# A change to a kernel

A Trainium2 kernel in raw Bass. Each change is traced through the code before it is run; then its result is given, and at the end why.

## The inputs

From the reference program:

~~~python
D_MODEL = 1024
BATCH = 1
SEQ = 256
DEPTH = 2
GRID_W = 64
CTX_LEN = 256
N_EVEN = (DEPTH + 1) // 2
N_ODD = DEPTH // 2
MLA_HEADS = 8
QK_NOPE_DIM = 64
QK_ROPE_DIM = 32
QK_HEAD_DIM = QK_NOPE_DIM + QK_ROPE_DIM
V_HEAD_DIM = 64
Q_LORA_RANK = 384
KV_LORA_RANK = 256
QK_SCALE = QK_HEAD_DIM ** -0.5
ROPE_BASE = 10000.0
BLOCK_Q = 128
CONV_GROUPS = 8
CONV_GROUP_DIM = 64
CONV_DIM = CONV_GROUPS * CONV_GROUP_DIM
CONV_WIDTH = 3
CONV_OFFSET = Q_LORA_RANK + KV_LORA_RANK + QK_ROPE_DIM
IN_PROJ_DIM = CONV_OFFSET + 3 * CONV_DIM
MIX_OUT_DIM = MLA_HEADS * V_HEAD_DIM + CONV_DIM
FOURIER_GROUPS = 4
FOURIER_GROUP_DIM = D_MODEL // FOURIER_GROUPS
D_FF = ((8 * D_MODEL + 3 * 256 - 1) // (3 * 256)) * 256
EPS = 1e-6
POOL_WINDOWS = (2, 4, 8, 16)
POOL_GROUP = 64
POOL_WIDTH = POOL_GROUP * len(POOL_WINDOWS)
ATTN_HEADS = 4
ATTN_HEAD_DIM = 64
ATTN_WIDTH = ATTN_HEADS * ATTN_HEAD_DIM
IDX_HEADS = 8
IDX_DIM = 64
TOPK_MAX = 256
Q_BLOCK = 128
HGRN_HEADS = 4
HGRN_EXPAND = 128
def setup_inputs(seed=0):
    out = dict(first_inputs(seed))
    for name, value in second_inputs(seed + 1).items():
        if name != "x":
            out[name + "_2"] = value
    return out
def setup_inputs(seed=0):
    import zlib
    import numpy as np
    out = dict(_drawn_inputs(seed))
    spreads = {}
    factors = {'ctx': 3.344,
     'norm2_g': 3.248,
     'q_norm_g': 8.0,
     'kv_norm_g': 8.0,
     'q_gain': 8.0,
     'k_gain': 8.0,
     'b_ada_2': 4.918,
     'pool_scale_2': 8.0,
     'hgrn_lb_2': 8.0,
     'hgrn_norm_g_2': 28.252,
     'rel_bias_2': 2.987}
    for name, (base, spread) in spreads.items():
        noise = np.random.default_rng([zlib.crc32(name.encode()), seed]).standard_normal(out[name].shape)
        drawn = base * np.exp(spread * noise) if base else spread * noise
        out[name] = __import__('jax').numpy.asarray(drawn.astype(out[name].dtype))
    for name, factor in factors.items():
        out[name] = (out[name] * factor).astype(out[name].dtype)
    return out
~~~

## The kernel

This version passes the check below. Parts that the changes do not touch are left out, as marked.

~~~python
from contextlib import ExitStack
import numpy as np
import concourse.bass as bass
from concourse import mybir
ALU = mybir.AluOpType
ACT = mybir.ActivationFunctionType
F32 = mybir.dt.float32
AX = mybir.AxisListType.X
P = 128
T = 256
D = 1024
KD = D // P
TT = T // P
FF = 2816
KF = FF // P
DEPTH = 2
MLA_H, NOPE, ROPE, VD = 8, 64, 32, 64
QKD = NOPE + ROPE
QL, KVL = 384, 256
KQ, KKV = QL // P, KVL // P
CONV = 512
KC = CONV // P
QK_SCALE = QKD ** -0.5
AH, IH = 4, 8
TOPK = 64
BUCKETS, MAX_DIST = 32, 128
HH = 4
KEY_MAX = float(np.float32(1.0 - 1e-6))
ALPHA = (2 * DEPTH) ** 0.25
IDX_SCALE = (64 ** -0.5) * (IH ** -0.5)
AT_SCALE = 64 ** -0.5
TAKEN, UNSEEN = -3.3e38, -3.0e38
SUBS = ["mla", "ffn", "fourier", "ffn", "ffn", "mix", "ffn", "ffn", "mix", "ffn"]
FIRST2 = 4
RAW = 4
MODC = 3 * D
ADA_N = MODC // P
FIRST_GATE = 2 * D // P
FIRST_N = FIRST_GATE // 2
BY_PE = (1, 3, 5, 7)
BY_DVE = (0, 2, 4, 6)
ADA_SLOTS = 3
ADA_BEFORE_CONTEXT, ADA_BEFORE_KEYS, ADA_AFTER_KEYS = 2, 15, 9
ADA_IN_MLA, ADA_IN_FFN = ADA_N - FIRST_GATE + ADA_N, 2 * ADA_N
ADA_PER_RESULT = [3, 3, 3, 3, 3, 3, 0, 0]
ADA_PER_UNIT = [0, 0] + [(ADA_IN_FFN - 18) * (n + 1) // (KF - 2) - (ADA_IN_FFN - 18) * n // (KF - 2) for n in range(KF - 2)]
SLOTS = 3
SLOT = 4096
NBANK = 3
HF, HQ, QI, KI, AQ, AK, HG = 0, 4, 8, 12, 13, 15, 17
NPROJ = 21
LEVELS = [64, 32, 16, 8, 4]
LEVEL_STEPS = 2 + len(LEVELS)
HEAD_ORDER = [0, 2, 1, 3]
VC, NVEC = {}, 0
for _name, _n in (("norm_g", 32), ("q_norm", 3), ("kv_norm", 2), ("q_gain", 2), ("conv", 12), ("ln_g", 48),
                  ("ln_b", 48), ("pool_scale", 4), ("lb", 8), ("hgrn_norm", 8)):
    VC[_name] = NVEC
    NVEC += _n
FIRST_PHASE = {"mla": "in_a", "ffn": "w13", "fourier": "dft", "mix": "qi"}
class Phase:
    def __init__(self, name, src, nb, cols, first, unit0, per):
        self.name, self.src, self.nb, self.cols, self.first = name, src, nb, cols, first
        self.unit0, self.per = unit0, per
def build(nc, I, out, stop=10, dbg=None):
    subs = SUBS[:stop]
    with ExitStack() as ctx:
        def sb(name, shape):
            return ctx.enter_context(nc.sbuf_tensor(name, shape, F32))
        def sem(name):
            return ctx.enter_context(nc.semaphore(name))
        ring = [sb(f"ring{i}", [P, SLOT]) for i in range(SLOTS)]
        ada_ring = [sb(f"ada_ring{i}", [P, D]) for i in range(ADA_SLOTS)]
        crow = sb("crow", [P, 2, D])
        sums = sb("sums", [P, 3, 24])
        sums_ctx = sb("sums_ctx", [P, 16])
        x = sb("x", [P, KD, T])
        xc = sb("xc", [P, KD, T])
        sq = sb("sq", [P, KD, T])
        h = sb("h", [P, KD, T])
        big = sb("big", [P, 24, T])
        proj = sb("proj", [P, 24, T])
        rec = sb("rec", [P, 16, T])
        tok = sb("tok", [P, TT, 1024])
        att = sb("att", [P, 8, T])
        yab = sb("yab", [P, 4, T])
        sil = sb("sil", [P, 2, T])
        sd = sb("sd", [P, T])
        rstd = sb("rstd", [P, T])
        bias = sb("bias", [P, AH, TT, T])
        cols = sb("cols", [P, 3, KD])
        csil = sb("csil", [P, 3, KD])
        ada_b = sb("ada_b", [P, 10, 24])
        mod = sb("mod", [P, 24])
# ... lines 95 to 106 left out
        lin = [ctx.enter_context(nc.psum_tensor(f"lin{i}", [P, 512], F32)) for i in range(NBANK)]
        pstat = ctx.enter_context(nc.psum_tensor("pstat", [P, 512], F32))
        pa = [ctx.enter_context(nc.psum_tensor(f"small_ps{i}", [P, 512], F32)) for i in range(4)]
        keys_second = [pstat, pstat, pa[0], pa[1]]
        bias_rows = nc.dram_tensor("bias_rows", [AH, P * 512 + 512], F32, kind="Internal").ap()
# ... lines 112 to 216 left out
        def nth(eng, s, times=1):
            key = (str(eng.engine), s.num)
            followed[key] = followed.get(key, 0) + times * (16 if s.num in by_dma else 1)
            return followed[key]
        by_dma = {x.num for x in (s_bias_dma, s_bias_rows_dma, s_cols_dma, s_ctx_dma, s_result_dma, s_tables_dma, s_x_dma,
                                      s_crow_dma, s_crow2_dma)}
        phases, takes, unit0, unit_end = [], [], {}, []
        count = {"a": 0, "d": 0}
        def phase(s, name, src, nb, width, units, taker):
            first = phases[-1].first + phases[-1].nb if phases else 0
            phases.append(Phase((s, name), src, nb, width, first, len(takes), units // nb))
            unit_end.extend(len(takes) + (b + 1) * (units // nb) for b in range(nb))
            unit0[s, name] = len(takes)
            for _ in range(units):
                count[taker] += 1
                takes.append((taker, count[taker]))
        nf = nm = 0
        for s, kind in enumerate(subs):
            if kind == "mla":
                phase(s, "in_a", I["w_in_a"], 1, 4096, 3, "a")
# ... lines 237 to 243 left out
            elif kind == "fourier":
                phase(s, "dft", I["dft"], 1, 2048, 12, "a")
                phase(s, "wf", I["w_f"], 2, 4096, 8, "d")
            elif kind == "ffn":
                phase(s, "w13", I["w13"][nf], KF // 2, 4096, KF, "d")
                phase(s, "w2", I["w2"][nf], KD, FF, KD, "d")
                nf += 1
# ... lines 251 to 263 left out
        def blocks(eng, ph):
            whole = ph.nb // SLOTS if ph.nb >= 2 * SLOTS else 0
            if whole:
                with eng.Fori(0, whole) as i:
                    for j in range(SLOTS):
                        yield i, j
            for b in range(whole * SLOTS, ph.nb):
                yield b // SLOTS, b % SLOTS
        def taken(u):
            who, n = takes[u]
            return (s_taken_by_act if who == "a" else s_taken_by_dve), n
# ... lines 275 to 285 left out
        def q_square(n):
            at = n % 2 * 384
            return att[:].rearrange("p a b -> p (a b)")[:, at:at + 384].rearrange("p (h d) -> p h d", d=QKD)
        def k_square(j):
            return att[:, 4 + 2 * (j % 2):6 + 2 * (j % 2)].rearrange("p a b -> p (a b)").rearrange("p (h d) -> p h d", d=NOPE)
        def k_tok(j):
            at = j % 2 * MLA_H * QKD
            return rec[:, 8:16].rearrange("p a b -> p (a b)")[:, at:at + MLA_H * QKD].rearrange("p (h d) -> p h d", d=QKD)
        def attention_p(n):
            return sq[:, 2 * (n % 3):2 * (n % 3) + 2]
        def attention_p_turned(n):
            return att[:, 2 * (n % 2):2 * (n % 2) + 2]
        def folded(s):
            return s < len(subs) and (s in (1, 3) or s > FIRST2)
        def folds_before(s):
            return sum(folded(n) for n in range(s))
        def tiles_scaled(s):
            return KD * (2 + sum(n and (folded(n) or n < FIRST2) for n in range(s + 1)))
# ... lines 304 to 307 left out
        def raw_shift(r, c):
            return small[:, 48 + 2 * r + c:49 + 2 * r + c]
        def raw_pair(r):
            return rec[:, 12 + 2 * (r % 2):14 + 2 * (r % 2)]
        def first_weights(n):
            place = (big[:, 0:8], big[:, 8:16], big[:, 16:24], proj[:, 0:8], proj[:, 8:16], proj[:, 16:24],
                     h[:], rec[:, 0:8])[n]
            return place.rearrange("p a b -> p (a b)")
        def first_rows(i):
            return bias[0:2, 2 + i].rearrange("p a b -> p (a b)")
# ... lines 318 to 332 left out
            def load(ph, i, j):
                n, slot = ph.first + j, (ph.first + j) % SLOTS
                if not isinstance(i, int):
                    sp.wait_ge(s_unit, i * SLOTS * ph.per + (ph.unit0 + (j + 1 - SLOTS) * ph.per))
                elif i * SLOTS + n >= SLOTS:
                    sp.wait_ge(s_unit, unit_end[i * SLOTS + n - SLOTS])
                sp.dma_start(ring[slot][:, 0:ph.cols], ph.src[i * SLOTS + j]).then_inc(s_weights[slot], 16)
# ... lines 340 to 368 left out
        def _(pool):
            pool.memset(ones[:], 1.0).then_inc(s_fills, 1)
            pool.memset(eps[:, 0:1], 1e-6).then_inc(s_fills, 1)
            pool.memset(eps[:, 1:2], 1e-5).then_inc(s_fills, 1)
            pool.wait_ge(s_ada_first_dma[FIRST_N - 1], 16)
            for n in range(ADA_N * len(subs) - FIRST_GATE):
                if n >= ADA_SLOTS:
                    pool.wait_ge(s_ada_used, n - ADA_SLOTS + 1)
                pool.dma_start(ada_ring[n % ADA_SLOTS][:], I["ada"][n]).then_inc(s_ada_dma[n % ADA_SLOTS], 16)
        @block.scalar
        def _(act):
            A = nc.scalar.activation
            def take(u, pairs):
                act.wait_ge(s_unit, (u) + 1)
                for dst, lo, hi, p0, p1 in pairs:
                    src = lin[u % NBANK][p0:p1, lo:hi]
                    if len(dst.shape) == 3:
                        src = src.rearrange("p (a b) -> p a b", a=dst.shape[1])
                    ins = A(dst, src, ACT.Copy)
                ins.then_inc(s_taken_by_act, 1)
# ... lines 389 to 396 left out
            def bias_rows_out():
                for a in range(AH):
                    act.wait_ge(s_bias_row_summed, nth(act, s_bias_row_summed))
                    rows = tok[:].rearrange("p a b -> p (a b)")[:, a * 512:(a + 1) * 512]
                    A(rows, pa[a][:], ACT.Copy).then_inc(s_bias_row_taken, 1)
            def bias_rows_stored():
                act.wait_ge(s_bias_row_taken, nth(act, s_bias_row_taken, AH))
                for a in range(AH):
                    rows = tok[:].rearrange("p a b -> p (a b)")[:, a * 512:(a + 1) * 512]
                    act.dma_start(bias_rows[a, 0:P * 512].rearrange("(p s) -> p s", s=512), rows)\
                       .then_inc(s_bias_rows_dma, 16)
            def deviation(e=0):
                act.wait_ge(s_sums_over_features, nth(act, s_sums_over_features))
                A(sd[:], pstat[:, 0:T], ACT.Sqrt, scale=1.0 / D, bias=eps[:, e:e + 1]).then_inc(s_deviation, 1)
            def squares(dst, src, last_unit=None):
                for k in range(0, KD, 2):
                    if last_unit is not None:
                        act.wait_ge(*taken(last_unit - (KD - 1) + k + 1))
                    A(dst[:, k:k + 2], src[:, k:k + 2], ACT.Square).then_inc(s_squares, 1)
            def col(name, n=0):
                return vec[:, VC[name] + n:VC[name] + n + 1]
            def fold_in(s, before):
                centred = s > FIRST2
                if s < len(subs):
                    act.wait_ge(s_fold_ready, nth(act, s_fold_ready))
                for k in range(0, KD, 2):
                    if centred:
                        act.wait_ge(s_x_centred, nth(act, s_x_centred))
                    for c in (k, k + 1):
                        if not centred:
                            act.wait_ge(*taken(before - (KD - 1) + c))
                        if s < len(subs):
                            A(fold[:, c, 0:T], (xc if centred else x)[:, c], ACT.Copy,
                              scale=fold_gain[:, c:c + 1]).then_inc(s_folded, 1)
                    if not centred or s == len(subs):
                        A(sq[:, k:k + 2], (xc if centred else x)[:, k:k + 2], ACT.Square).then_inc(s_fold_squares, 1)
                if centred and s < len(subs):
                    for k in range(0, KD, 2):
                        A(sq[:, k:k + 2], xc[:, k:k + 2], ACT.Square).then_inc(s_fold_squares, 1)
                deviation(1 if centred else 0)
            def h_from_scaled():
                for k in range(KD):
                    act.wait_ge(s_x_scaled, nth(act, s_x_scaled))
                    A(h[:, k], xc[:, k], ACT.Identity, scale=fold_gain[:, k:k + 1],
                      bias=fold_shift[:, k:k + 1]).then_inc(s_h_ready, 1)
            def mla(s):
                u = unit0[s, "in_a"]
                def latent(u, parts, squared):
                    act.wait_ge(s_unit, u + 1)
                    for dst, lo, hi, gain in parts:
                        src = lin[u % NBANK][:, lo:hi]
                        if len(dst.shape) == 3:
                            src = src.rearrange("p (a b) -> p a b", a=dst.shape[1])
                        A(dst, src, ACT.Copy, scale=gain)
                    n = squared.shape[1]
                    A(squared, lin[u % NBANK][:, 0:n * T].rearrange("p (a b) -> p a b", a=n),
                      ACT.Square).then_inc(s_taken_by_act, 1)
                def gate_values(name, at):
                    for c in range(2):
                        take(unit0[s, name] + c, [(proj[:, at + 2 * c:at + 2 * c + 2], 0, 512, 0, P)])
                def key_squares(j):
                    act.wait_ge(s_keys_made, nth(act, s_keys_made))
                    if j >= 2:
                        act.wait_ge(s_key_sums, j - 1)
                    A(k_square(j), pa[j][:].rearrange("p (h d) -> p h d", d=NOPE), ACT.Square).then_inc(s_key_squares, 1)
                def key_deviation(j):
                    act.wait_ge(s_key_sums, j + 1)
                    A(k_sd[:, 8 * j:8 * j + 8], k_sd[:, 8 * j:8 * j + 8], ACT.Sqrt, scale=1.0 / QKD,
                      bias=eps[:, 0:1]).then_inc(s_key_deviation, 1)
                kh = big[0:QKD, 0:16].rearrange("p (h t) c -> p h (t c)", t=2)
                qh = big[0:QKD, 16:24]
                def place_keys(j):
                    act.wait_ge(s_keys_turned, j + 1)
                    for half in range(2):
                        ins = A(kh[:, 4 * half:4 * half + 4, j * P:j * P + P],
                                (pa[j], keys_second[j])[half][0:QKD].rearrange("p (h c) -> p h c", h=4), ACT.Copy)
                    ins.then_inc(s_keys_placed, 1)
                def place_queries(tt):
                    act.wait_ge(s_queries_turned, tt + 1)
                    for half in range(2):
                        ins = A(qh[:, 4 * half:4 * half + 4, tt * P:tt * P + P],
                                pa[2 * tt + half][0:QKD].rearrange("p (h c) -> p h c", h=4), ACT.Copy, scale=qk_gain)
                    ins.then_inc(s_queries_placed, 1)
# ... lines 480 to 546 left out
            def mix(s):
                l = subs[:s].count("mix")
                um, ug = unit0[s, "mproj"] - 2, unit0[s, "gates"]
                def pair(u, at):
                    take(u, [(proj[:, at:at + 2], 0, 512, 0, P)])
                def index_relu(ns):
                    for n in ns:
                        act.wait_ge(s_index_products, nth(act, s_index_products))
                        if n >= 2:
                            act.wait_ge(s_index_relu_used, nth(act, s_index_relu_used))
                        A(att[:, 2 * (n % 2):2 * (n % 2) + 2],
                          pa[n % 4][:].rearrange("p (a b) -> p a b", a=2), ACT.Relu).then_inc(s_index_relu, 1)
                def by_tokens(u, tt, at):
                    take(u, [(tok[:, tt, at:at + 512], 0, 512, 0, P)])
                def exp_level(n):
                    act.wait_ge(s_exponents, nth(act, s_exponents))
                    A(xc[:, 4:8], xc[:, 0:4], ACT.Exp).then_inc(s_level_exps, 1)
                    if n == 6:
                        A(xc[:, 0:4], xc[:, 0:4], ACT.Exp, scale=-1.0).then_inc(s_level_exps, 1)
                def gate_logits(m):
                    take(ug + m, [(big[:, 2 * m:2 * m + 2], 0, 512, 0, P)])
                def shifted(r, at):
                    act.wait_ge(s_raw_scaled, nth(act, s_raw_scaled))
                    for c in range(2):
                        ins = A(proj[:, at + c], proj[:, at + c], ACT.Identity, bias=raw_shift(r, c))
                    ins.then_inc(s_taken_by_act, 1)
# ... lines 573 to 652 left out
                for m in range(8, 12):
                    act.wait_ge(s_unit, (ug + m) + 1)
                    A(big[:, 2 * m:2 * m + 2], lin[(ug + m) % NBANK][:].rearrange("p (a b) -> p a b", a=2),
                      ACT.Sigmoid).then_inc(s_taken_by_act, 1)
            for s, kind in enumerate(subs):
                before = unit0[s, FIRST_PHASE[kind]] - 1
                if s == 0:
# ... lines 660 to 680 left out
                if kind == "mla":
# ... lines 682 to 689 left out
                    act.wait_ge(s_crow2_dma, nth(act, s_crow2_dma))
                    A(crow[:, 1], crow[:, 1], ACT.Silu).then_inc(s_silu_rows, 1)
                    mla(s)
                if kind == "ffn":
                    u0 = unit0[s, "w13"]
                    for n in range(KF):
                        if n >= 2:
                            act.wait_ge(*taken(u0 + n - 2))
                        if folded(s) and n < RAW:
                            act.wait_ge(s_raw_scaled, nth(act, s_raw_scaled))
                            A(sil[:, n % 2], raw_pair(n)[:, 0], ACT.Silu, bias=raw_shift(n, 0)).then_inc(s_silu, 1)
                            if n == 0:
                                h_from_scaled()
                        else:
                            act.wait_ge(s_unit, (u0 + n) + 1)
                            A(sil[:, n % 2], lin[(u0 + n) % NBANK][:, 0:T], ACT.Silu).then_inc(s_silu, 1)
                if kind == "fourier":
                    u = unit0[s, "dft"]
                    for n in range(8):
                        take(u + n, [(big[:, 2 * n:2 * n + 2], 0, 512, 0, P)])
                    for n in range(4):
                        take(u + 8 + n, [(h[:, 2 * n:2 * n + 2], 0, 512, 0, P)])
                if kind == "mix":
                    mix(s)
            fold_in(len(subs), None)
            for k in range(KD):
                g, b = VC["ln_g"] + 8 * (len(subs) - 1 - FIRST2) + k, VC["ln_b"] + 8 * (len(subs) - 1 - FIRST2) + k
                act.wait_ge(s_x_scaled, nth(act, s_x_scaled))
                A(x[:, k], xc[:, k], ACT.Identity, scale=vec[:, g:g + 1], bias=vec[:, b:b + 1]).then_inc(s_x_new, 1)
        @block.vector
        def _(dve):
            V = nc.vector
            def col(name, n=0):
                return vec[:, VC[name] + n:VC[name] + n + 1]
            ada_blocks = [0]
            def ada(n):
                for _ in range(n):
                    m = ada_blocks[0]
                    ada_blocks[0] += 1
                    if m >= ADA_N * len(subs) - FIRST_GATE:
                        return
                    s, b = divmod(m + FIRST_GATE, ADA_N)
                    if s == FIRST2 and b == 0:
                        dve.wait_ge(s_silu_rows, nth(dve, s_silu_rows))
                    dve.wait_ge(s_ada_dma[m % ADA_SLOTS], (m // ADA_SLOTS + 1) * 16)
                    w = ada_ring[m % ADA_SLOTS][:]
                    V.tensor_tensor_reduce(w, w, crow[:, 0 if s < FIRST2 else 1],
                                           1.0, 0.0, ALU.mult, ALU.add, sums[:, s % 3, b:b + 1]).then_inc(s_ada_used, 1)
            def keep_modulation(s):
                dve.wait_ge(s_ada_used, ADA_N * (s + 1) - FIRST_GATE)
                V.tensor_tensor(ada_b[:, s], sums[:, s % 3], ada_b[:, s], ALU.add).then_inc(s_modulation_kept, 1)
                dve.wait_ge(s_modulation_kept, nth(dve, s_modulation_kept))
            def first_products(groups):
                for n in groups:
                    dve.wait_ge(s_ada_first_dma[n], 16)
                    w = first_weights(n).rearrange("p (m k) -> p m k", m=2)
                    for m in range(2):
                        at = 2 * n + m
                        V.tensor_tensor_reduce(xc[:, 0:4].rearrange("p a b -> p (a b)"), w[:, m], crow[:, 0], 1.0, 0.0,
                                               ALU.mult, ALU.add, sums[:, 0, at:at + 1])
                        V.tensor_tensor_reduce(w[:, m], w[:, m], ctx_row, 1.0, 0.0, ALU.mult, ALU.add,
                                               sums_ctx[:, at:at + 1]).then_inc(s_dve_chain, 1)
                        dve.wait_ge(s_dve_chain, nth(dve, s_dve_chain))
            def first_sums():
                dve.wait_ge(s_first_turned, nth(dve, s_first_turned))
                for c, total in enumerate((sums[:, 0, 0:16], sums_ctx[:])):
                    ps = lin[2][:, c:16:2].rearrange("p (n m) -> p n m", m=2)
                    total = total.rearrange("p (n m) -> p n m", m=2)[:, BY_PE[0]:8:2]
                    ins = V.tensor_copy(total, ps)
                ins.then_inc(s_dve_chain, 1)
                dve.wait_ge(s_dve_chain, nth(dve, s_dve_chain))
            def fold_gains(s):
                dve.wait_ge(s_h_ready, KD * s)
                shift, scale = ada_b[:, s, 0:8], ada_b[:, s, 8:16]
                g = VC["norm_g"] + 8 * s if s < FIRST2 else VC["ln_g"] + 8 * (s - FIRST2 - 1)
                V.scalar_tensor_tensor(fold_gain, scale, 1.0, vec[:, g:g + 8], ALU.add, ALU.mult).then_inc(s_dve_chain, 1)
                if s < FIRST2:
                    V.tensor_copy(fold_shift, shift).then_inc(s_dve_chain, 1)
                else:
                    b = VC["ln_b"] + 8 * (s - FIRST2 - 1)
                    V.tensor_scalar(next_gain, vec[:, g:g + 8], ALPHA, None, ALU.mult)
                    V.tensor_scalar(next_shift, vec[:, b:b + 8], ALPHA, None, ALU.mult)
                    V.scalar_tensor_tensor(fold_shift, scale, 1.0, vec[:, b:b + 8], ALU.add, ALU.mult).then_inc(s_dve_chain, 1)
                    dve.wait_ge(s_dve_chain, nth(dve, s_dve_chain, 2))
                    V.tensor_tensor(fold_shift, fold_shift, shift, ALU.add).then_inc(s_dve_chain, 1)
                dve.wait_ge(s_dve_chain, nth(dve, s_dve_chain, 2 if s < FIRST2 else 1))
                V.tensor_copy(fold[:, :, T:T + 1], fold_shift.unsqueeze(2)).then_inc(s_fold_ready, 1)
            def fold_statistics(s):
                if s > FIRST2:
                    dve.wait_ge(s_mean_sums, nth(dve, s_mean_sums))
                    for k in range(0, KD, 2):
                        ps = pa[2][:, 0:T].unsqueeze(1).broadcast_to([P, 2, T])
                        V.scalar_tensor_tensor(xc[:, k:k + 2], ps, -1.0 / D, x[:, k:k + 2],
                                               ALU.mult, ALU.add).then_inc(s_x_centred, 1)
                    dve.wait_ge(s_x_centred, nth(dve, s_x_centred, 4))
                dve.wait_ge(s_fold_squares, nth(dve, s_fold_squares, 4))
                V.tensor_tensor(sq[:, 0:4], sq[:, 0:4], sq[:, 4:8], ALU.add).then_inc(s_dve_chain, 1)
# ... lines 787 to 789 left out
            def scaled_tiles(s):
                for k in range(KD):
                    V.tensor_tensor(xc[:, k], (xc if s > FIRST2 else x)[:, k], rstd[:], ALU.mult).then_inc(s_x_scaled, 1)
            def next_tiles(s):
                if s > FIRST2:
                    dve.wait_ge(s_x_scaled, tiles_scaled(s))
                    for k in range(KD):
                        V.tensor_scalar(x[:, k], xc[:, k], next_gain[:, k:k + 1], next_shift[:, k:k + 1], ALU.mult, ALU.add)
            def raw_scaled(u, r, dst):
                dve.wait_ge(s_unit, u + 1)
                banks = (lin[u % NBANK], second_bank[r])
                for c in range(2):
                    V.tensor_copy(raw_shift(r, c), banks[c][:, T:T + 1])
                for c in range(2):
                    ins = V.tensor_tensor(dst[:, c], banks[c][:, 0:T], rstd[:], ALU.mult)
                ins.then_inc(s_raw_scaled, 1)
            def modulation(s):
                if folded(s):
                    V.tensor_copy(mod[:, 16:24], ada_b[:, s, 16:24]).then_inc(s_dve_chain, 1)
                    dve.wait_ge(s_dve_chain, nth(dve, s_dve_chain))
                    if s > FIRST2:
                        V.tensor_scalar(mod[:, 16:24], mod[:, 16:24], 1.0, 0.5 if subs[s] == "ffn" else 1.0,
                                        ALU.add, ALU.mult).then_inc(s_dve_chain, 1)
                        dve.wait_ge(s_dve_chain, nth(dve, s_dve_chain))
                    return
                if s:
                    V.tensor_copy(mod[:], ada_b[:, s]).then_inc(s_dve_chain, 1)
                else:
                    V.tensor_tensor(mod[:, 0:16], sums[:, 0, 0:16], ada_b[:, 0, 0:16], ALU.add).then_inc(s_dve_chain, 1)
                dve.wait_ge(s_dve_chain, nth(dve, s_dve_chain))
                scale, gate = mod[:, 8:16], mod[:, 16:24]
                if s < FIRST2:
                    g = vec[:, VC["norm_g"] + 8 * s:VC["norm_g"] + 8 * s + 8]
                    if s == 0:
                        V.tensor_tensor(modc[:], sums_ctx[:], ada_b[:, 0, 0:16], ALU.add).then_inc(s_dve_chain, 1)
                        dve.wait_ge(s_dve_chain, nth(dve, s_dve_chain))
                        V.scalar_tensor_tensor(modc[:, 8:16], modc[:, 8:16], 1.0, g, ALU.add, ALU.mult).then_inc(s_dve_chain, 1)
                        dve.wait_ge(s_dve_chain, nth(dve, s_dve_chain))
                    V.scalar_tensor_tensor(scale, scale, 1.0, g, ALU.add, ALU.mult).then_inc(s_modulation_ready, 1)
                    dve.wait_ge(s_modulation_ready, nth(dve, s_modulation_ready))
                else:
                    V.tensor_scalar(gate, gate, 1.0, 0.5 if subs[s] == "ffn" else 1.0, ALU.add, ALU.mult).then_inc(s_dve_chain, 1)
                    dve.wait_ge(s_dve_chain, nth(dve, s_dve_chain))
                    V.tensor_scalar(scale, scale, 1.0, None, ALU.add).then_inc(s_modulation_ready, 1)
                    dve.wait_ge(s_modulation_ready, nth(dve, s_modulation_ready))
            def make_rstd(dst):
                dve.wait_ge(s_deviation, nth(dve, s_deviation))
                V.reciprocal(dst, sd[:]).then_inc(s_rstd_made, 1)
                dve.wait_ge(s_rstd_made, nth(dve, s_rstd_made))
            def residual(s, name):
                if s + 1 < len(subs):
                    keep_modulation(s + 1)
                if folded(s + 1):
                    fold_gains(s + 1)
                u0 = unit0[s, name]
                for m in range(KD):
                    dve.wait_ge(s_unit, u0 + m + 1)
                    V.scalar_tensor_tensor(x[:, m], lin[(u0 + m) % NBANK][:, 0:T], mod[:, 16 + m:17 + m], x[:, m],
                                           ALU.mult, ALU.add).then_inc(s_taken_by_dve, 1)
                    if s >= FIRST2 and m:
                        dve.wait_ge(*taken(u0 + m))
                        before = x[:, 0] if m == 1 else rstd[:]
                        V.tensor_tensor(rstd[:], before, x[:, m], ALU.add).then_inc(s_tiles_added, 1)
                        dve.wait_ge(s_tiles_added, nth(dve, s_tiles_added))
                    if name == "w2":
                        ada(ADA_PER_RESULT[m])
                dve.wait_ge(*taken(u0 + KD - 1))
            def mla(s):
                u = unit0[s, "in_a"]
                ada(ADA_BEFORE_KEYS - ADA_BEFORE_CONTEXT)
                dve.wait_ge(s_ada_used, ADA_N - FIRST_GATE)
                V.tensor_tensor(mod[:, 16:24], sums[:, 0, 16:24], ada_b[:, 0, 16:24], ALU.add).then_inc(s_dve_chain, 1)
                dve.wait_ge(s_dve_chain, nth(dve, s_dve_chain))
                def rotated(dst, v, tab, spare):
                    t, w = spare
                    V.tensor_tensor(t, v, tab[0], ALU.mult)
                    pairs_of = lambda a: a.rearrange("p n (f o e) -> p n f o e", f=2, o=2)
                    for o in range(2):
                        for f in range(2):
                            ins = V.tensor_tensor(pairs_of(w)[:, :, f, o], pairs_of(v)[:, :, f, 1 - o],
                                                  pairs_of(tab[1])[:, :, f, o], ALU.mult)
                    ins.then_inc(s_dve_chain, 1)
                    dve.wait_ge(s_dve_chain, nth(dve, s_dve_chain))
                    return V.tensor_tensor(dst, t, w, ALU.add)
                spare = [yab[:, i].rearrange("p (n d) -> p n d", d=ROPE) for i in range(2)]
                dve.wait_ge(*taken(u + 4))
                kpe = proj[:, 19, 0:P].rearrange("p (n d) -> p n d", d=ROPE)
                V.tensor_reduce(k_rope_squares, proj[:, 20, 0:P].rearrange("p (n d) -> p n d", d=ROPE), AX, ALU.add)
                rotated(kpe[:, 0:2], kpe[:, 0:2], [rope_tab[:, 1, :, c] for c in range(2)],
                        [v[:, 0:2] for v in spare])
                k_gain = gain_rows.rearrange("p (w c d) -> p w c d", w=2, c=2)[:, 1, 0].unsqueeze(1)
                V.tensor_tensor(kpe[:, 2:4], kpe[:, 2:4], k_gain.broadcast_to([P, 2, ROPE]), ALU.mult).then_inc(s_dve_chain, 1)
                dve.wait_ge(s_dve_chain, nth(dve, s_dve_chain))
                for n in range(4):
                    tt, half = n // 2, n % 2
                    dve.wait_ge(s_query_squares, nth(dve, s_query_squares))
                    at = 8 * tt + 4 * half
                    V.tensor_reduce(q_squares[:, at:at + 4], q_square(n), AX, ALU.add).then_inc(s_query_squares_used, 1)
                    if half:
                        dve.wait_ge(*taken(unit0[s, "uq"] + n))
                        v = q_tok[:, tt, :, NOPE:QKD]
                        tab = [rope_tab[:, 0, tt, c].unsqueeze(1).broadcast_to([P, MLA_H, ROPE]) for c in range(2)]
                        rotated(v, v, tab, spare).then_inc(s_queries_rotated, 1)
                        dve.wait_ge(s_queries_rotated, nth(dve, s_queries_rotated))
                dve.sem_inc(s_rope_tables_used, 1)
                dve.wait_ge(s_latent_deviation, nth(dve, s_latent_deviation))
                V.reciprocal(latent_r, latent_sd).then_inc(s_latent_rstd, 1)
                dve.wait_ge(s_latent_rstd, nth(dve, s_latent_rstd))
                V.tensor_tensor(latent_r2, latent_r, latent_r, ALU.mult).then_inc(s_dve_chain, 1)
                dve.wait_ge(s_dve_chain, nth(dve, s_dve_chain))
                for tt in range(TT):
                    ins = V.tensor_scalar(q_sd[:, 8 * tt:8 * tt + 8], q_squares[:, 8 * tt:8 * tt + 8],
                                          latent_r2[:, tt:tt + 1], None, ALU.mult)
                ins.then_inc(s_query_sums, 1)
                def key_sums(j):
                    dve.wait_ge(s_key_squares, nth(dve, s_key_squares))
                    V.tensor_reduce(k_squares[:, 8 * j:8 * j + 8], k_square(j), AX, ALU.add).then_inc(s_dve_chain, 1)
                    dve.wait_ge(s_dve_chain, nth(dve, s_dve_chain))
                    V.tensor_scalar(k_sd[:, 8 * j:8 * j + 8], k_squares[:, 8 * j:8 * j + 8], latent_r2[:, 2 + j:3 + j],
                                    k_rope_squares[:, j:j + 1], ALU.mult, ALU.add).then_inc(s_key_sums, 1)
# ... lines 910 to 937 left out
                key_normed(3)
                ada(ADA_AFTER_KEYS)
                dve.wait_ge(*taken(unit0[s, "in_c1"] + 1))
                zp = rec[:].rearrange("p a b -> p (a b)")[:, 0:KC * (T + 2)].rearrange("p (k t) -> p k t", k=KC)
# ... lines 942 to 958 left out
                for n in range(2 * MLA_H + 1):
# ... lines 960 to 976 left out
                    if n > 2 and n % 2:
                        ada(1)
                ada(ADA_IN_MLA - ada_blocks[0])
            def mix(s):
                l = subs[:s].count("mix")
                key, run, q_l, k_l = rec[:, 0:4], rec[:, 4:8], rec[:, 8:12], rec[:, 12:16]
                q = proj[:, HQ:HQ + 4]
# ... lines 984 to 1008 left out
                def largest(rounds):
                    for r in rounds:
                        for tt in range(TT):
                            src = sil[:, tt] if r == 0 else work[:, tt]
                            V.max(top8[:, 8 * tt:8 * tt + 8], src).then_inc(s_dve_chain, 1)
                            dve.wait_ge(s_dve_chain, nth(dve, s_dve_chain))
                            V.match_replace(work[:, tt], top8[:, 8 * tt:8 * tt + 8], src, TAKEN).then_inc(s_dve_chain, 1)
                            dve.wait_ge(s_dve_chain, nth(dve, s_dve_chain))
# ... lines 1017 to 1034 left out
                def halves(v, m):
                    return v.rearrange("p a b -> p (a b)").rearrange("p (b r) -> p b r", r=2 * m)
                def exponents(n):
                    d = xc[:, 0:4]
                    if n < 6:
                        m = ([P] + LEVELS)[n]
                        a, e = halves(run, m), halves(d, m)
                        mid = a[:, :, m - 1:m].broadcast_to([P, a.shape[1], m])
                        V.tensor_tensor(e[:, :, 0:m], mid, a[:, :, 0:m], ALU.subtract)
                        V.tensor_tensor(e[:, :, m:2 * m], a[:, :, m:2 * m], mid, ALU.subtract).then_inc(s_exponents, 1)
                    else:
                        a, e = halves(run, 2), halves(d, 2)
                        mid = a[:, :, 1:2].broadcast_to([P, a.shape[1], 4])
                        V.tensor_tensor(e, a, mid, ALU.subtract).then_inc(s_exponents, 1)
# ... lines 1049 to 1169 left out
            for s, kind in enumerate(subs):
# ... lines 1171 to 1176 left out
                    modulation(0)
                    dve.wait_ge(s_x_dma, nth(dve, s_x_dma))
                elif folded(s):
                    fold_statistics(s)
                elif s < FIRST2:
                    make_rstd(rstd[:])
                if folded(s):
                    u0 = unit0[s, FIRST_PHASE[kind]]
                    raw_scaled(u0, 0, raw_pair(0) if kind == "ffn" else proj[:, QI:QI + 2])
                    scaled_tiles(s)
                    if kind == "mix":
                        raw_scaled(u0 + 1, 1, proj[:, QI + 2:QI + 4])
                        next_tiles(s)
                elif s < FIRST2:
                    for k in range(KD):
                        V.scalar_tensor_tensor(xc[:, k], x[:, k], mod[:, 8 + k:9 + k], rstd[:], ALU.mult, ALU.mult)\
                         .then_inc(s_x_scaled, 1)
                else:
                    dve.wait_ge(s_h_ready, KD * (s + 1))
                    V.tensor_scalar(x[:], x[:], ALPHA, None, ALU.mult).then_inc(s_dve_chain, 1)
                    dve.wait_ge(s_dve_chain, nth(dve, s_dve_chain))
                if kind == "mla":
                    ada(ADA_BEFORE_CONTEXT)
                    make_rstd(yab[:, 0])
                    for k in range(KD):
                        V.scalar_tensor_tensor(rec[:, 8 + k], rec[:, 8 + k], modc[:, 8 + k:9 + k], yab[:, 0],
                                               ALU.mult, ALU.mult).then_inc(s_x_scaled, 1)
                    mla(s)
                    residual(s, "wo")
                if kind == "fourier":
                    residual(s, "wf")
                if kind == "ffn":
                    ffn = subs[:s].count("ffn")
                    u0 = unit0[s, "w13"]
                    for n in range(KF):
                        if folded(s) and n < RAW:
                            if n:
                                raw_scaled(u0 + n, n, raw_pair(n))
                            dve.wait_ge(s_raw_scaled, nth(dve, s_raw_scaled))
                            dve.wait_ge(s_silu, ffn * KF + n + 1)
                            V.scalar_tensor_tensor(big[:, n], raw_pair(n)[:, 1], raw_shift(n, 1), sil[:, n % 2],
                                                   ALU.add, ALU.mult).then_inc(s_taken_by_dve, 1)
                            if n == 1:
                                next_tiles(s)
                        else:
                            dve.wait_ge(s_silu, ffn * KF + n + 1)
                            V.tensor_tensor(big[:, n], sil[:, n % 2], lin[(u0 + n) % NBANK][:, T:2 * T],
                                            ALU.mult).then_inc(s_taken_by_dve, 1)
                        ada(ADA_PER_UNIT[n])
                    residual(s, "w2")
                if kind == "mix":
                    mix(s)
                    residual(s, "wout")
                if s + 1 < len(subs):
                    modulation(s + 1)
            fold_statistics(len(subs))
            scaled_tiles(len(subs))
        @block.tensor
        def _(pe):
            mm = nc.tensor.matmul
            def slot_of(ph, i, j):
                n = ph.first + j
                pe.wait_ge(s_weights[n % SLOTS], (i + (n // SLOTS + 1)) * 16)
                return ring[n % SLOTS]
            def bank(u, i=0, per=0):
                if isinstance(i, int):
                    u, i = u + i * per, 0
                    if u >= NBANK:
                        pe.wait_ge(*taken(u - NBANK))
                    return lin[u % NBANK]
                s, n = taken(u - NBANK)
                pe.wait_ge(s, i * per + n)
                return lin[u % NBANK]
            def tile_sum(dst, w, at, nk, rhs, m=P, step=None):
                for k in range(nk):
                    lo = at + k * (step or m)
                    ins = mm(dst, w[:, lo:lo + m], rhs(k), start=k == 0, stop=k == nk - 1)
                return ins
            def over_features(src, nk, dst):
                for k in range(nk):
                    ins = mm(dst, ones[:], src(k), start=k == 0, stop=k == nk - 1)
                return ins
            def squares_summed():
                for k in range(KD):
                    if k % 2 == 0:
                        pe.wait_ge(s_squares, nth(pe, s_squares))
                    ins = mm(pstat[:, 0:T], ones[:], sq[:, k], start=k == 0, stop=k == KD - 1)
                ins.then_inc(s_sums_over_features, 1)
            tiles_folded = [0]
            def fold_tile(k):
                while tiles_folded[0] <= folds_before(s) * KD + k:
                    pe.wait_ge(s_folded, nth(pe, s_folded))
                    tiles_folded[0] += 1
                return fold[:, k]
            def folded_squares_summed():
                pe.wait_ge(s_squares_added, nth(pe, s_squares_added))
                for k in range(2):
                    ins = mm(pstat[:, 0:T], ones[:], sq[:, k], start=k == 0, stop=k == 1)
                ins.then_inc(s_sums_over_features, 1)
            def raw_unit(ph, r):
                w = slot_of(ph, 0, r // 2)
                u = ph.unit0 + r
                b = bank(u)
                for c, dst in enumerate((b, second_bank[raw_number[0]])):
                    ins = tile_sum(dst[:, 0:T + 1], w, (2 * (r % 2) + c) * KD * P, KD, fold_tile)
                ins.then_inc(s_unit, 1)
                raw_number[0] += 1
                if raw_number[0] == 1:
                    folded_squares_summed()
            raw_number = [0]
            tiles_of_h = [0]
            def h_tile(k):
                while tiles_of_h[0] <= s * KD + k:
                    pe.wait_ge(s_h_ready, nth(pe, s_h_ready))
                    tiles_of_h[0] += 1
                return h[:, k]
            tiles_merged = [0]
            def merged_tile(k):
                while tiles_merged[0] <= subs[:s].count("mix") * KD + k:
                    pe.wait_ge(s_branches_merged, nth(pe, s_branches_merged))
                    tiles_merged[0] += 1
                return h[:, k]
            def first_modulation(groups):
                for n in groups:
                    i = BY_PE.index(n)
                    pe.wait_ge(s_ada_first_dma[n], 16)
                    for k in range(KD):
                        ins = mm(lin[i // 2][0:2, i % 2 * T:i % 2 * T + T], csil[:, 0:2, k],
                                 first_weights(n)[:, k * T:(k + 1) * T], start=k == 0, stop=k == KD - 1)
                    if i % 2:
                        ins.then_inc(s_first_rows, 1)
            def first_turned():
                for i in range(len(BY_PE)):
                    if i % 2 == 0:
                        pe.wait_ge(s_first_rows_taken, nth(pe, s_first_rows_taken))
                    for m in range(2):
                        at = i % 2 * T + m * P
                        ins = nc.tensor.transpose(lin[2][:, 4 * i + 2 * m:4 * i + 2 * m + 2],
                                                  first_rows(i // 2)[:, at:at + P], ident[0:2, 0:2])
                ins.then_inc(s_first_turned, 1)
            def project(s, name, rhs):
                ph = by_name[s, name]
                nk = ph.cols // (ph.per * P)
                for i, j in blocks(pe, ph):
                    w = slot_of(ph, i, j)
                    for c in range(ph.per):
                        b = bank(ph.unit0 + j * ph.per + c, i, SLOTS * ph.per)
                        tile_sum(b[:, 0:T], w, c * nk * P, nk, rhs).then_inc(s_unit, 1)
            def pairs(ph, i, j, units, rhs):
                w = slot_of(ph, i, j)
                for c in range(units):
                    b = bank(ph.unit0 + j * ph.per + c, i, SLOTS * ph.per)
                    for g in range(2):
                        ins = tile_sum(b[:, g * T:(g + 1) * T], w, (2 * c + g) * KD * P, KD, rhs)
                    ins.then_inc(s_unit, 1)
            def turn(dst, src):
                return nc.tensor.transpose(dst, src, ident[:])
# ... lines 1334 to 1385 left out
                def turn_keys(j):
                    pe.wait_ge(s_keys_normed, j + 1)
                    if j:
                        pe.wait_ge(s_keys_placed, (0, 1, 1, 2)[j])
                    for half in range(2):
                        for a in range(4):
                            ins = turn((pa[j], keys_second[j])[half][0:QKD, a * P:a * P + P], k_tok(j)[:, 4 * half + a])
                    ins.then_inc(s_keys_turned, 1)
                def turn_queries(tt):
                    pe.wait_ge(s_queries_rotated, tt + 1)
                    pe.wait_ge(s_keys_placed, 4)
                    for half in range(2):
                        for a in range(4):
                            ins = turn(pa[2 * tt + half][0:QKD, a * P:a * P + P], q_tok[:, tt, 4 * half + a])
                    ins.then_inc(s_queries_turned, 1)
# ... lines 1401 to 1409 left out
                def gate_unit(name, c):
                    ph = by_name[s, name]
                    w = slot_of(ph, 0, 0)
                    b = bank(ph.unit0 + c)
                    for g in range(2):
                        ins = tile_sum(b[:, g * T:(g + 1) * T], w, (2 * c + g) * KD * P, KD, lat)
                    ins.then_inc(s_unit, 1)
# ... lines 1417 to 1427 left out
                def logits(n):
                    a, tt = n // 2, n % 2
                    if n >= NBANK:
                        pe.wait_ge(s_row_exp, n - NBANK + 1)
                    q = big[0:QKD, 16 + a, tt * P:tt * P + P]
                    mm(lin[n % NBANK][:], q, kh[:, a], start=True, stop=True).then_inc(s_logits, 1)
# ... lines 1434 to 1497 left out
            def mix(s):
                l = subs[:s].count("mix")
                rhs = h_tile
                pe.wait_ge(s_mixer_tables_dma, 3 * 16)
                um, ug = unit0[s, "mproj"] - 2, unit0[s, "gates"]
                q_l, k_l = rec[:, 8:12], rec[:, 12:16]
                def proj_unit(n):
                    ph = by_name[s, "mproj"]
                    w = slot_of(ph, 0, n // 2 - 1)
                    b = bank(um + n)
                    for c in range(2):
                        ins = tile_sum(b[:, c * T:(c + 1) * T], w, (2 * (n % 2) + c) * KD * P, KD, rhs)
                    ins.then_inc(s_unit, 1)
                def index_products(ns):
                    for n in ns:
                        if n >= 4:
                            pe.wait_ge(s_index_relu, nth(pe, s_index_relu))
                        tt, pair, lo = n // 4, n % 4 // 2, (n % 2) * 64
                        for c in range(2):
                            ins = mm(pa[n % 4][:, c * T:(c + 1) * T],
                                     proj[lo:lo + 64, QI + 2 * pair + c, tt * P:tt * P + P],
                                     proj[lo:lo + 64, KI], start=True, stop=True)
                        ins.then_inc(s_index_products, 1)
                def by_tokens(u, name, tt):
                    w = slot_of(by_name[s, name], 0, 0)
                    b = bank(u)
                    for k in range(KD):
                        ins = mm(b[:], h[:, k, tt * P:tt * P + P], w[:, k * 512:(k + 1) * 512],
                                 start=k == 0, stop=k == KD - 1)
                    ins.then_inc(s_unit, 1)
                def gate_unit(m):
                    w = slot_of(by_name[s, "gates"], m // 2 // SLOTS, m // 2 % SLOTS)
                    b = bank(ug + m)
                    for c in range(2):
                        ins = tile_sum(b[:, c * T:(c + 1) * T], w, (2 * (m % 2) + c) * KD * P, KD, rhs)
                    ins.then_inc(s_unit, 1)
# ... lines 1534 to 1654 left out
            def bias_rows_made():
                pe.wait_ge(s_tables_dma, nth(pe, s_tables_dma, 7))
                for a in range(AH):
                    rb = work[0:BUCKETS].rearrange("p a b -> p (a b)")[:, a * P:(a + 1) * P]
                    mm(pa[a][:], rb, sil[0:BUCKETS].rearrange("p a b -> p (a b)"),
                       start=True, stop=True).then_inc(s_bias_row_summed, 1)
                pe.wait_ge(s_bias_row_taken, nth(pe, s_bias_row_taken, AH))
            pe.wait_ge(s_fills, nth(pe, s_fills, 3))
            for s, kind in enumerate(subs):
                if s == 0:
                    bias_rows_made()
# ... lines 1666 to 1675 left out
                if kind == "fourier":
                    fourier(s)
                    project(s, "wf", lambda k: h[:, k])
                if kind == "ffn":
                    ph = by_name[s, "w13"]
                    raw_number[0] = 0
# ... lines 1682 to 1694 left out
def tables():
# ... lines 1696 to 1711 left out
    S, U = i[:, None], i[None, :]
# ... lines 1713 to 1729 left out
def feature_major(v):
    v = np.asarray(v)
    if v.ndim == 1:
        return v.reshape(-1, P).T
    return v.T.reshape(-1, P, v.shape[0]).transpose(1, 0, 2)
def blocks_of(w, per):
    k, n = w.shape
    return w.reshape(k // P, P, n // (P * per), per, P).transpose(2, 1, 3, 0, 4).reshape(n // (P * per), P, -1)
def rows_in(w):
    return w.reshape(-1, P, w.shape[1]).transpose(1, 0, 2).reshape(P, -1)
def gate_up(a, b):
    k, n = a.shape
    w = np.stack([a.reshape(k, n // P, P), b.reshape(k, n // P, P)], 2).reshape(k, 2 * n)
    return blocks_of(w, 4)
def layout(v):
    L = tables()
    L["x"] = feature_major(v["x"][0])
    L["ctx"] = feature_major(v["ctx"][0])
    L["cols"] = np.stack([feature_major(v["c"][0]), feature_major(v["c_ctx"]), feature_major(v["c_2"][0])], 1)
    ada = np.concatenate([v["ada_w"].reshape(DEPTH, D, 2, MODC).transpose(0, 2, 1, 3).reshape(4, D, MODC),
                          v["w_ada_2"].reshape(DEPTH, D, 3, MODC).transpose(0, 2, 1, 3).reshape(6, D, MODC)])
    rows = ada.transpose(0, 2, 1).reshape(10 * ADA_N, P, D)
    L["ada"] = rows[FIRST_GATE:]
    L["ada_first"] = rows[:FIRST_GATE].reshape(FIRST_N, 2, P, D).transpose(0, 2, 1, 3).reshape(FIRST_N, P, 2 * D)
    L["ada_pe"] = ada[0, :, :2 * D].reshape(KD, P, FIRST_N, T).transpose(2, 1, 0, 3).reshape(FIRST_N, P, 2 * D)[list(BY_PE)]
    L["crow"] = np.broadcast_to(np.stack([v["c"][0], v["c_2"][0]]), (P, 2, D))
    L["crow_ctx"] = np.broadcast_to(v["c_ctx"], (P, D))
# ... lines 1757 to 1804 left out
def kernel(**inputs):
    import concourse.bacc as bacc
    from concourse.bass_utils import run_bass_kernel_spmd
    nc = bacc.Bacc("TRN2", target_bir_lowering=False, num_devices=1)
    laid = layout({k: np.asarray(a) for k, a in inputs.items()})
    I = {k: nc.dram_tensor(f"in_{k}", a.shape, mybir.dt.from_np(a.dtype), kind="ExternalInput").ap()
         for k, a in laid.items()}
    out = nc.dram_tensor("out", (P, KD, T), F32, kind="ExternalOutput").ap()
    build(nc, I, out)
    r = run_bass_kernel_spmd(nc, [{f"in_{k}": a for k, a in laid.items()}], core_ids=[0])
    y = r.results[0]["out"]
    return np.ascontiguousarray(y.transpose(1, 0, 2).reshape(D, T).T[None])
~~~

## The check

Each version is built for the chip and then run in the instruction-level simulator with its race detector on. The run must end, and the outputs must be finite and agree with the reference within bounds. A version can fail by a data race, a semaphore race, a deadlock, NaN or inf, wrong values, a read of memory that it has not written, or a refusal by the build. The simulator fills memory that was never written with NaN and refuses most reads of bytes that still belong to an earlier tile.

## Change 1, to the kernel above

~~~diff
--- before.py
+++ after.py
@@ -41,9 +41,8 @@
 BY_DVE = (0, 2, 4, 6)
 ADA_SLOTS = 3
 ADA_BEFORE_CONTEXT, ADA_BEFORE_KEYS, ADA_AFTER_KEYS = 2, 15, 9
-ADA_IN_MLA, ADA_IN_FFN = ADA_N - FIRST_GATE + ADA_N, 2 * ADA_N
-ADA_PER_RESULT = [3, 3, 3, 3, 3, 3, 0, 0]
-ADA_PER_UNIT = [0, 0] + [(ADA_IN_FFN - 18) * (n + 1) // (KF - 2) - (ADA_IN_FFN - 18) * n // (KF - 2) for n in range(KF - 2)]
+ADA_IN_MLA = ADA_N - FIRST_GATE + ADA_N
+ADA_PER_FFN = [48, 36, 36, 36, 36, 0]
 SLOTS = 3
 SLOT = 4096
 NBANK = 3
@@ -735,6 +734,10 @@
                     w = ada_ring[m % ADA_SLOTS][:]
                     V.tensor_tensor_reduce(w, w, crow[:, 0 if s < FIRST2 else 1],
                                            1.0, 0.0, ALU.mult, ALU.add, sums[:, s % 3, b:b + 1]).then_inc(s_ada_used, 1)
+            def share(blocks_in_all, parts, n):
+                return blocks_in_all * (n + 1) // parts - blocks_in_all * n // parts if n < parts else 0
+            def ffn_before(s):
+                return subs[:s].count("ffn")
             def keep_modulation(s):
                 dve.wait_ge(s_ada_used, ADA_N * (s + 1) - FIRST_GATE)
                 V.tensor_tensor(ada_b[:, s], sums[:, s % 3], ada_b[:, s], ALU.add).then_inc(s_modulation_kept, 1)
@@ -852,7 +855,7 @@
                         V.tensor_tensor(rstd[:], before, x[:, m], ALU.add).then_inc(s_tiles_added, 1)
                         dve.wait_ge(s_tiles_added, nth(dve, s_tiles_added))
                     if name == "w2":
-                        ada(ADA_PER_RESULT[m])
+                        ada(share(ADA_PER_FFN[ffn_before(s)] * 3 // 8, KD - 2, m))
                 dve.wait_ge(*taken(u0 + KD - 1))
             def mla(s):
                 u = unit0[s, "in_a"]
@@ -1222,7 +1225,7 @@
                             dve.wait_ge(s_silu, ffn * KF + n + 1)
                             V.tensor_tensor(big[:, n], sil[:, n % 2], lin[(u0 + n) % NBANK][:, T:2 * T],
                                             ALU.mult).then_inc(s_taken_by_dve, 1)
-                        ada(ADA_PER_UNIT[n])
+                        ada(share(ADA_PER_FFN[ffn] * 5 // 8, KF - 2, n - 2) if n > 1 else 0)
                     residual(s, "w2")
                 if kind == "mix":
                     mix(s)
~~~

### Trace

**Step 1. The diff, hunk by hunk.**
- Constants: `ADA_IN_FFN`, `ADA_PER_RESULT` and `ADA_PER_UNIT` go. `ADA_IN_MLA` keeps its value, and `ADA_PER_FFN = [48, 36, 36, 36, 36, 0]` appears.
- Vector block: two Python helpers, `share` and `ffn_before`, are added. They emit no instruction.
- `residual`, name "w2": the number of `ada` blocks after result m becomes `share(ADA_PER_FFN[ffn_before(s)] * 3 // 8, KD - 2, m)`. It touches `ada_ring`, `sums`, `s_ada_dma` and `s_ada_used`.
- FFN unit loop: the number after unit n becomes `share(ADA_PER_FFN[ffn] * 5 // 8, KF - 2, n - 2) if n > 1 else 0`. It touches the same objects.

**Step 2. Constants and names.**
MODC = 3072, ADA_N = 24, FIRST_GATE = 16, FIRST_N = 8, KD = 8, KF = 22. `ADA_IN_MLA` = 24 - 16 + 24 = 32, as before. The stream has 24 * 10 - 16 = 224 blocks in all. 32 + 48 + 4 * 36 = 224, so the table as written is meant to cover it exactly. `subs` holds "ffn" at s = 1, 3, 4, 6, 7, 9, so six entries are needed and six exist. `ffn` in the unit loop is assigned before the loop by `ffn = subs[:s].count("ffn")`, the same value `ffn_before(s)` gives. Indices are in range. The printed code has no other use of the removed names.

**Step 3. Does `share` telescope?**
For n < parts it is floor(B(n+1)/parts) - floor(Bn/parts), so the sum over n = 0..parts-1 is exactly B. Beyond parts it is 0. In `residual` parts = 6, so m = 6 and 7 give 0. In the unit loop n - 2 runs 0..19 with parts 20, and the guard keeps n = 0, 1 at zero. Each sum is therefore its B. The only rounding is in how B itself is formed: `* 5 // 8` and `* 3 // 8` are floored separately.

**Step 4. First FFN, s = 1.**
Entry 48: the units get 48 * 5 // 8 = 30, the results 48 * 3 // 8 = 18. Results are 3,3,3,3,3,3,0,0, and the units give 1, 2, 1, 2 and so on, both identical to the old lists. `mla(0)` ends with `ada(ADA_IN_MLA - ada_blocks[0])`, which brings the count to 32 whatever came earlier. `residual(0, "wo")` calls `keep_modulation(1)`, which waits for 24 * 2 - 16 = 32: met. After the 22 units of s = 1 the count is 62. `keep_modulation(2)` wants 24 * 3 - 16 = 56: met. After the eight results it is 80.

**Step 5. Fourier, s = 2.**
The vector branch is only `residual(s, "wf")`. Its first act is `keep_modulation(3)`, wanting 24 * 4 - 16 = 80: met exactly. Name "wf" does not reach the `ada` call, so the count stays 80.

**Step 6. Second FFN, s = 3.**
Entry 36. Units: 36 * 5 // 8 = 180 // 8 = 22. By hand: n = 2 gives 22*1//20 - 0 = 1; n = 11 (index 9) gives 22*10//20 - 22*9//20 = 11 - 9 = 2; n = 21 (index 19) gives 22 - 20 = 2; the rest give 1. The total is 20 + 2 = 22. The first of these, m = 80, has divmod(96, 24) = (4, 0), so it first waits on `s_silu_rows`. The scalar engine increments that in its "mla" branch before `mla(s)`, so the wait is met. The count after the unit loop is 80 + 22 = 102.

Next comes `residual(3, "w2")`. Its first lines are `if s + 1 < len(subs): keep_modulation(s + 1)`, thus `keep_modulation(4)`: `dve.wait_ge(s_ada_used, ADA_N * (s + 1) - FIRST_GATE)` with 24 * 5 - 16 = 104. The question is whether 102 can become 104. The old code had 80 + 30 = 110 here, so it passed with 6 to spare.

**Step 7. Who else increments `s_ada_used`?**
In the printed code the only increment is `.then_inc(s_ada_used, 1)` on the `tensor_tensor_reduce` in `ada`, issued by the vector engine itself. The pool only waits on it: `pool.wait_ge(s_ada_used, n - ADA_SLOTS + 1)`. The result-side blocks (13 of them here) sit in the loop after `keep_modulation`, behind the wait on the same in-order stream, so they cannot supply the missing two.

Could an `ada` call hide in left-out vector lines between s = 1 and s = 3? Lines 787 to 789 end `fold_statistics`, and lines 1171 to 1176 open the sub-layer loop. A call confined to s = 0 would be absorbed by the top-up to 32. One on the later path is not shown. The old and new budgets both account for every block without one: 32 + 192 = 224 in the new table, and exactly 80 at `keep_modulation(3)` in both. The printed counts leave 102.

**Step 8. What the stall does.**
The vector engine stays at 104 with 102 reached. The tensor engine issues w2 results into three `lin` banks, and `bank` then waits `taken(u - NBANK)` for a vector take that never comes. The scalar engine reaches `fold_in(4, ...)`. Is `folded(4)` true? s = 4 is neither in (1, 3) nor above FIRST2, so that fold is not used, but the scalar engine's next work on x still depends on vector takes. The pool has loaded blocks up to its three-slot lead, m = 102 to 104, and then waits for `s_ada_used`. Nothing moves.

**Step 9. Remaining places.**
The s = 3 results would get 36 * 3 // 8 = 13, so each 36 entry yields 35 blocks, one lost per FFN. That drift would be a second shortfall later, as `keep_modulation(9)` wants 224, but it lies behind the first stall.

Are there new neighbour hazards before the stall? Every unit n ≥ 2 of s = 3 still carries at least one `ada` block, as before. Each product waits on `s_silu`, and each `ada` waits on its own slot's `s_ada_dma` value. `sums[:, s % 3]` for s = 4 is column group 1, whose earlier user s = 1 was consumed by `keep_modulation(1)` in the same stream long before. No race is added ahead of the stall.

Operands are unchanged and no space grows, so the build has nothing new to refuse.

**Step 10. Weighing.**
The stall at s = 3 depends on no timing: a wait for 104 on a semaphore that only the waiting engine raises, and which stands at 102. It precedes any output, so wrong values cannot be seen first. The forecast is a deadlock in `keep_modulation(4)`, at the start of the w2 part of the second FFN.

Verdict before the run: it deadlocks (chance of passing: 2 in 100).

### Result

The version deadlocked.

~~~text
DeadlockException: Deadlock detected!
simulate(): machine quiescent with 41 timeline(s) still parked — deadlock:
  core 0 I-1564: parked on SemWait { wait: SyncWait { sync_type: semaphore, id: 180, ant_name: Some("modulation_ready"), wait_mode: sem_ge_imm, wait_value: Some(3), wait_reg: None }, receive_overhead_ns: 4 }
  core 0 I-240: parked on SemWait { wait: SyncWait { sync_type: semaphore, id: 109, ant_name: Some("units_summed"), wait_mode: sem_ge_imm, wait_value: Some(103), wait_reg: None }, receive_overhead_ns: 0 }
  core 0 I-3129: parked on SemWait { wait: SyncWait { sync_type: semaphore, id: 106, ant_name: Some("ada_blocks_used"), wait_mode: sem_ge_imm, wait_value: Some(104), wait_reg: None }, receive_overhead_ns: 7 }
  core 0 I-6647: parked on SemWait { wait: SyncWait { sync_type: semaphore, id: 111, ant_name: Some("units_taken_by_dve"), wait_mode: sem_ge_reg, wait_value: None, wait_reg: Some("PE_tmp_6644") }, receive_overhead_ns: 29 }
[cut]
~~~

## Trying a fix

Step 6 found it: `keep_modulation(4)` waits for `ada_blocks_used` 104 at 102, as I-3129 shows in the cut message. The repair needs 24 unit blocks per 36 and no rounding loss (step 9); rounding 22.5 up gives only 23, whereas two thirds and one third divide exactly.

~~~diff
--- before.py
+++ after.py
@@ -856,5 +856,5 @@
                         dve.wait_ge(s_tiles_added, nth(dve, s_tiles_added))
                     if name == "w2":
-                        ada(share(ADA_PER_FFN[ffn_before(s)] * 3 // 8, KD - 2, m))
+                        ada(share(ADA_PER_FFN[ffn_before(s)] // 3, KD - 2, m))
                 dve.wait_ge(*taken(u0 + KD - 1))
             def mla(s):
@@ -1226,5 +1226,5 @@
                             V.tensor_tensor(big[:, n], sil[:, n % 2], lin[(u0 + n) % NBANK][:, T:2 * T],
                                             ALU.mult).then_inc(s_taken_by_dve, 1)
-                        ada(share(ADA_PER_FFN[ffn] * 5 // 8, KF - 2, n - 2) if n > 1 else 0)
+                        ada(share(ADA_PER_FFN[ffn] * 2 // 3, KF - 2, n - 2) if n > 1 else 0)
                     residual(s, "w2")
                 if kind == "mix":
~~~

The counts at `keep_modulation(2)` to `keep_modulation(9)` become 64, 80, 104, 140, 152, 176, 212 and 224 against demands of 56, 80, 104, 128, 152, 176, 200 and 224. Every wait is met, five exactly. No group of `sums` is overwritten before its `keep_modulation` has read it. The risk left is the new presence of blocks in s = 7, should a left-out line reuse `crow` or `ada_ring` there; that seems unlikely. Chance of passing: 90 in 100.

The patched version passed the check.

The run confirms that every `keep_modulation` wait is met; the patched version was not run on a chip. The patch cures the fault, gives up the five-to-three split and moves s = 1 to 32 and 16. The cause's "24 unit blocks per 36" holds for s = 3 and 6; s = 4 and 7 need 12. The forecast's "unlikely" about `crow` and `ada_ring` guessed at left-out lines. Neither hunk was tested alone.

## Why change 1 failed

A wait on a semaphore that only the waiting stream raises must be reachable from increments issued before it. This follows from the placement of `keep_modulation` ahead of the result loop in `residual` and from the vector engine's program order. Before the change the second FFN's units carried 30 blocks, so the count stood at 110. A chip would hang too, since the debugging page of the Trainium skill names unsatisfiable semaphore waits as a cause of hangs; not run.

The trace in hindsight. The forecast was right, and step 6 decided it. Step 7 is false where it says the "old and new budgets both account for every block": the table sums to 192, which with the 32 up to `mla` makes 224, but the two floors issue 35 per entry of 36, so only 220 blocks are issued. Step 9 says as much. Its second shortfall is real but would first bite at `keep_modulation(6)`: 80 + 35 + 35 = 150 against 152; not run. The patched version lacks it, since 48 and 36 divide by 3.

In step 8, "The scalar engine reaches `fold_in(4, ...)`" rests on left-out lines, and the message does not bear it out: no printed wait is on that fold, while I-1564 is parked on `modulation_ready` 3, which the vector engine would raise in `modulation(4)`, behind its own stall. Step 7's doubt about unseen `ada` calls is settled as far as it matters: the vector engine's park at 104 shows that none supplied the missing two.

To carry over. When work that feeds a counted wait is redistributed over loops on the waiting engine's own stream, recompute the running count at every such wait, floors included, rather than only the grand total.
